# A change to a kernel

A Trainium2 kernel in raw Bass. Each change is traced through the code before it is run; then its result is given, and at the end why.

## The inputs

From the reference program:

~~~python
D_MODEL = 2048
BATCH = 1
SEQ = 256
DEPTH = 1
N_MIXERS = 2
N_A_LAYERS = (DEPTH + N_MIXERS - 1) // N_MIXERS
N_B_LAYERS = DEPTH // N_MIXERS
HGRN_EXPAND = 128
HGRN_HEADS = D_MODEL // HGRN_EXPAND
HGRN_KEY_DIM = HGRN_HEADS * HGRN_EXPAND
HGRN_HEAD_V = D_MODEL // HGRN_HEADS
CHUNK = 64
CONV_WIDTH = 3
FFN_DIM = 5632
EPS = 1e-6
HEAD_DIM = 128
SB_HEADS = D_MODEL // (2 * HEAD_DIM)
GDN_HEADS = D_MODEL // (2 * HEAD_DIM)
SB_WIDTH = SB_HEADS * HEAD_DIM
GDN_WIDTH = GDN_HEADS * HEAD_DIM
D_MIX = SB_WIDTH + GDN_WIDTH
N_IN = 3 * SB_WIDTH + 4 * GDN_WIDTH + 2 * GDN_HEADS
SB_BLOCK = 128
SHORT_CONV = 4
N_MEM = 256
X_HEADS = 4
X_HEAD_DIM = 128
X_WIDTH = X_HEADS * X_HEAD_DIM
D_FF = (11 * D_MODEL) // 4
FFN_CONV = 3
_drawn_inputs = setup_inputs
def setup_inputs(seed=0):
    out = dict(first_inputs(seed))
    for name, value in second_inputs(seed + 1).items():
        if name != "x":
            out[name + "_2"] = value
    return out
def setup_inputs(seed=0):
    import zlib
    import numpy as np
    out = dict(_drawn_inputs(seed))
    spreads = {}
    factors = {'hgrn_gnorm': 3.05,
     'norm_post_mix': 3.175,
     'norm_pre_ffn': 3.008,
     'norm_post_ffn': 4.327,
     'mix_norm_2': 5.502,
     'gdn_norm_2': 8.0,
     'xattn_norm_2': 8.0,
     'mem_norm_2': 8.0,
     'ffn_norm_2': 6.218,
     'ffn_conv_bias_2': 6.364,
     'final_norm_2': 2.807}
    for name, (base, spread) in spreads.items():
        noise = np.random.default_rng([zlib.crc32(name.encode()), seed]).standard_normal(out[name].shape)
        drawn = base * np.exp(spread * noise) if base else spread * noise
        out[name] = __import__('jax').numpy.asarray(drawn.astype(out[name].dtype))
    for name, factor in factors.items():
        out[name] = (out[name] * factor).astype(out[name].dtype)
    return out
~~~

## The kernel

This version passes the check below. Parts that the changes do not touch are left out, as marked.

~~~python
from contextlib import ExitStack
import numpy as np
import concourse.bass as bass
from concourse import mybir
F32 = mybir.dt.float32
F32R = mybir.dt.float32r
U8 = mybir.dt.uint8
ALU = mybir.AluOpType
ACT = mybir.ActivationFunctionType
AXX = mybir.AxisListType.X
P = 128
T = 256
# ... lines 13 to 15 left out
FT = F // P
# ... lines 17 to 21 left out
LEVELS = 7
# ... lines 23 to 26 left out
VEC_AT, VEC_N = {}, 0
# ... lines 28 to 33 left out
STREAM = [("hg", HG_GROUPS * 4), ("hgout", 8 * 4), ("up1", UP_GROUPS * 4), ("down1", 8 * DOWN_BLOCKS),
          ("mix", 28 * 4), ("mixout", 8 * 4), ("xk", 2 * 4), ("xq", 2 * 4), ("xv", 2 * 4), ("xo", 8 * 1),
          ("up2", UP_GROUPS * 4), ("down2", 8 * DOWN_BLOCKS)]
RING = [(name, n // 2 if name == "xk" else n) for name, n in STREAM]
GROUPS = {"hg": 40, "hgout": 8, "up1": 44, "down1": 4, "mix": 28, "mixout": 8, "xk": 1, "xq": 2, "xv": 2,
          "xo": 4, "up2": 44, "down2": 4}
# ... lines 40 to 48 left out
class Steps:
    def __init__(self, sem, names):
        self.sem, self.names, self.n = sem, names, len(names)
    def count(self, name, turn=0):
        return self.n * turn + self.names.index(name) + 2
    def before(self, turn):
        return self.n * turn + 1
class Marks:
    def __init__(self, sem, names):
        self.sem, self.names = sem, names
    def count(self, name):
        return self.names.index(name) + 1
# ... lines 61 to 63 left out
def pause(n):
    for _ in range(n):
        yield
# ... lines 67 to 71 left out
def names(text):
    return text.split()
def build(nc, xT, memT, stream, tail, vecs, gates, consts, masks, outT):
    ctx = ExitStack()
    with ctx:
        def sb(name, shape, dt=F32, stack=None):
            return (stack or ctx).enter_context(nc.sbuf_tensor(name, shape, dt))
        def sem(name):
            return ctx.enter_context(nc.semaphore(name))
# ... lines 81 to 87 left out
        msk = sb("msk", [P, LEVELS, P], U8)
# ... lines 89 to 95 left out
        ident, ones, row_ge, row_le = (cst[:, c, :] for c in range(4))
# ... lines 97 to 108 left out
            xf = sb("xf", [P, DT, T], F32, st)
        with ExitStack() as st:
            os_ = sb("os_", [P, DT, 2 * T], F32R, st)
            hin = sb("hin", [P, 2, 5, 2 * T], F32, st)
# ... lines 113 to 120 stand in the diff
            sqh = sb("sqh", [P, 2 * T], F32R, st)[:]
            sql = sb("sql", [P, 2 * T], F32R, st)[:]
            ones_r = sb("ones_r", [P, P], F32R, st)[:]
            AD = sb("AD", [P, 4, P], F32, st)
            AO = sb("AO", [P, 2, 2, P], F32, st)
        with ExitStack() as st:
# ... lines 127 to 143 left out
            with ExitStack() as st2:
# ... lines 145 to 153 left out
                NLT = sb("NLT", [P, 4, P], F32, st2)
                ATr = sb("ATr", [P, 4, P], F32, st2)
                Tm = sb("Tm", [P, 4, P], F32, st2)
                TT = sb("TT", [P, 4, P], F32, st2)
                Z = sb("Z", [P, 4, P], F32, st2)
# ... lines 159 to 183 left out
        ps = ctx.enter_context(nc.psum_tensor("ps", [P, 4, 512], F32))
# ... lines 185 to 201 left out
        nV += [f"n7_{w}" for w in ("add0", "add1", "add2", "lo0", "lo1", "lo2", "lo3")]
        norm_act = Steps(sem("norm_act"), nA)
        norm_vec = Steps(sem("norm_vec"), nV)
        norm_pe = Steps(sem("norm_pe"), nP)
        act_names = {
            "n1": "h0 h1 w0 h2 h3 h4 h5 w1 h6 h7 h8 h9 w2 h10 h11 h12 h13 w3 h14 h15 sq0 sq1 sq2 sq3 sq4 sq5 sq6 sq7 r rr",
# ... lines 208 to 211 left out
        vec_names = {
            "n1": "w0 l0 w1 l1 w2 l2 w3 l3 xc0 xc1 xc2 xc3 xc4 xc5 xc6 xc7 s2 s1 rc",
            "n2": "g0 g1 s2 s1 rc g2 g30 g3", "n4": "s2 s1 rc",
            "n3": "x00 x01 x10 x11 l00 l01 l02 lo0 x20 x21 l10 l11 l12 lo1 x30 x31 l20 l21 l22 lo2 l30 l31 l32 lo3 s2 s1 rc",
            "n5": "x00 x01 x10 x11 l00 l01 l02 lo0 x20 x21 l10 l11 l12 lo1 x30 x31 l20 l21 l22 lo2 l30 l31 l32 lo3 s2 s1 rc",
            "n8": "lo0 lo1 lo2 s2 s1 rc lo3", "n10": "lo0 lo1 lo2 s2 s1 rc lo3",
            "n12": "p1 p2 s0 c0 o00 o01 o02 s1 c1 o10 o11 o12"}
# ... lines 219 to 221 left out
        NA = {n: Marks(sem(f"act_{n}"), names(t)) for n, t in act_names.items()}
        NV = {n: Marks(sem(f"vec_{n}"), names(t)) for n, t in vec_names.items()}
        NP = {n: Marks(sem(f"pe_{n}"), names(t)) for n, t in pe_names.items()}
# ... lines 225 to 235 stand in the diff
        summed = sem("summed")
        copies_begun = sem("copies_begun")
        early_in, early_scaled, early_made, early_kept = (sem(f"early_{w}") for w in ("in", "scaled", "made", "kept"))
        zeros_set = sem("zeros_set")
        gate_in, neg_in, gpad_set, mem_out = sem("gate_in"), sem("neg_in"), sem("gpad_set"), sem("mem_out")
        gt_act = Steps(sem("gt_act"), names("tlh beta abs ea e l egc egt"))
        gt_vec = Steps(sem("gt_vec"), names("tll half sum a sp g cum tot bgc"))
        gt_pe = Steps(sem("gt_pe"), names("both lg cum"))
        sb_act = Steps(sem("sb_act"), names("abs e l sph w hi"))
        sb_vec = Steps(sem("sb_vec"), names("zm sp spl w0 w lo"))
        sb_pe = Steps(sem("sb_pe"), names("z cs o"))
        gd_act_in = Steps(sem("gd_act_in"), names("silu sqk"))
        gd_act = Steps(sem("gd_act"), names(
            "ln r qe dt sz y1 vb kbe ktl y2 y3 y4 y5 y6 u0 nw"))
        gd_act_out = Steps(sem("gd_act_out"), names("vn osq oln or"))
        gd_vec_in = Steps(sem("gd_vec_in"), names("q0 q1 q2 q3 k0 k1 k2 k3 gbm bbm v0 v1 v2 v3"))
        gd_vec = Steps(sem("gd_vec"), names(
            "d k q Tm TT nl0 nl tt0 at0 at qd t0 t1 tt1 t2 tt2 t3 tt3 t4 tt4 t5 tt5 tt6 S"))
        gd_pool = Steps(sem("gd_pool"), names("z1 z2 z3 z4 z5 z6"))
        gd_vec_out = Steps(sem("gd_vec_out"), names("og os hi lo"))
        gd_pe = Steps(sem("gd_pe"), names(
            "ssq rows kk y0 tr y1 z1 y2 z2 y3 z3 y4 z4 y5 z5 y6 z6 uw S"))
        gd_pe_out = Steps(sem("gd_pe_out"), names("vn o os"))
        xa_act = Steps(sem("xa_act"), names("e0 e1 t0 t1 hi0 hi1"))
        xa_vec = Steps(sem("xa_vec"), names("mx0 nmx0 mx1 nmx1 rs0 p0 rs1 p1 lo0 lo1"))
        xa_pe = Steps(sem("xa_pe"), names("z0 z1 pt0 pt1 o0 o1"))
        hg_exp = sem("hg_exp")
        hg_set = sem("hg_set")
        mlp_vec = [Steps(sem(f"mlp_vec{k}"), names(
            "a00 a01 a10 a11 a20 a21 b00 b01 b10 b11 b20 b21 mul hi lo")) for k in range(2)]
        mlp_act = [Steps(sem(f"mlp_act{k}"), names("silu")) for k in range(2)]
# ... lines 267 to 310 left out
        def factor(s, c=None):
            return rc[:, NORMS.index(s)] if c is None else rc[:, NORMS.index(s), c:c + 1]
        def weigh_tokens(c, b, q, src, kt, par, start, stop):
            w = slice(q * 256, (q + 1) * 256)
# ... lines 315 to 318 left out
        def multiply(pe, lap, k, group, par, src, kb, first, last, side=None, norm=None,
# ... lines 320 to 326 left out
            elif norm in ("n3", "n5"):
                pe.wait_ge(NV[norm].sem, NV[norm].count(f"l{kb}0"))
            elif norm is not None:
                pe.wait_ge(NV[norm].sem, NV[norm].count(f"lo{kb}"))
            pe.wait_ge(lo_ready, SLOTS * r + b + 1 + SLOTS)
            for n in range(2):
                for q in range(4):
                    kt = 4 * kb + q
                    start, stop = kt == 4 * first, kt == 4 * last + 3
# ... lines 336 to 347 left out
                if side is not None:
                    next(side, None)
        def weigh_wide(pe, lap, k, group, par, src, kts, start, stop, marks, side):
# ... lines 351 to 354 left out
            for c in range(2):
                out = acc[:, 2 * par + c, :].rearrange("p (s n) -> p s n", s=2)
                for q, kt in enumerate(kts):
                    w = slice(kt % 4 * 256, (kt % 4 + 1) * 256)
# ... lines 359 to 363 left out
                    if q == len(kts) - 1 and marks:
                        if c == 1:
                            mm.then_inc(blk_used, 2)
                        elif stop:
                            mm.then_inc(chunk_done, 1)
                    if side is not None and q % 2:
# ... lines 370 to 376 left out
        def wide_product(eng, what, name, src, kbs, phase, mid, end, side=None, ready=None, held=False):
            lap = BLOCK_AT[name] // SLOTS
            first = 24 if phase else 0
            for f in range(4):
                grp = f + (4 if phase else 0)
                group = GROUP_AT[name] + grp
                for i in range(2 * len(kbs)):
# ... lines 384 to 387 left out
                    if what == "pe":
                        if i % 2 == 0:
                            kb = kbs[i // 2]
                            if ready is not None:
                                ready(eng, kb)
                            steps = side
                            if side is None:
# ... lines 395 to 398 left out
                    if i == 1 and f and side is None:
# ... lines 400 to 408 left out
                    if i % 2 and side is not None:
# ... lines 410 to 414 left out
                    if i % 2 == 0 and side is not None:
# ... lines 416 to 425 left out
        def last_factor(act, c):
# ... lines 427 to 429 left out
            nc.scalar.activation(lnr[:, c * P:(c + 1) * P], ident, ACT.Copy,
                                 scale=factor("n12", c)).then_inc(NA["n12"].sem, 1)
        def last_pairs(pe):
# ... lines 433 to 435 left out
            def tiles_of(kb, c, b, terms, last):
                out = acc[:, 2 * par + c, :].rearrange("p (s n) -> p s n", s=2)
                for q in range(4):
                    w, kt = slice(q * 256, (q + 1) * 256), 4 * kb + q
                    for term in terms:
                        t0 = (T if term == "low" else 0) + c * P
                        weights = wlo if term == "rest" else whi
                        mm = nc.tensor.matmul(out, acts[:, kt, t0:t0 + P], weights[:, b:b + 2, w], start=False,
                                              stop=last and q == 3 and term == terms[-1])
# ... lines 445 to 463 left out
        def last_row(pe, c):
            pe.wait_ge(NA["n12"].sem, NA["n12"].count(f"r{c}"))
            pe.wait_ge(NA["n12"].sem, NA["n12"].count("hi2"))
            nc.tensor.matmul(ps[:, c, 0:P], factor("n12", c).broadcast_to([P, P]), ident, start=True,
# ... lines 468 to 535 left out
        def square(act, s, f, c, src):
            n = NORMS.index(s)
            if f:
                last = {"n1": f"sq{2 * f + c - 2}", "n4": f"sq{f - 1}{c}"}
                act.wait_ge(NA[s].sem, NA[s].count(last.get(s, f"sq{f - 1}")))
# ... lines 541 to 555 left out
        def total(dve, s, last="sq3"):
            n = NORMS.index(s)
            dve.wait_ge(NA[s].sem, NA[s].count(last))
# ... lines 559 to 567 left out
        def broadcast(pe, s, bank):
            pe.wait_ge(NA[s].sem, NA[s].count("r"))
            for c in range(2):
                mm = nc.tensor.matmul(ps[:, bank, c * P:(c + 1) * P], factor(s, c).broadcast_to([P, P]), ident,
# ... lines 572 to 578 left out
        def turn_tensor(pe, s, f, ready):
# ... lines 580 to 584 left out
            for c in range(2):
                ready(pe, f, c)
                for j in range(4):
                    mm = nc.tensor.transpose(feature_rows(4 * f + j)[:, c * P:(c + 1) * P],
                                             x[:, f, c, j * P:(j + 1) * P], ident)
# ... lines 590 to 639 left out
        def tail_tensor(pe, s, name):
# ... lines 641 to 643 left out
            pe.wait_ge(NV[s].sem, NV[s].count("lo2"))
# ... lines 645 to 744 left out
        def opening_tensor(pe, s):
# ... lines 746 to 750 left out
            pe.wait_ge(NV[s].sem, NV[s].count("lo2"))
# ... lines 752 to 799 left out
        def piece(p):
            return slice(p * BLK // 2, (p + 1) * BLK // 2)
# ... lines 802 to 854 left out
        def first_turn(pe, u):
# ... lines 856 to 861 left out
            for j in range(4):
                mm = nc.tensor.transpose(ps[:, u % 4, j * P:(j + 1) * P], xf[:, 4 * f + j, c * P:(c + 1) * P], ident)
# ... lines 864 to 900 left out
        def first_vector(dve):
# ... lines 902 to 915 left out
            nc.vector.tensor_copy(msk[:].rearrange("p l n -> p (l n)"),
                                  KQ[:].rearrange("p a b -> p (a b)")[:, 0:LEVELS * P])
# ... lines 918 to 954 left out
        def memory_tensor(pe):
# ... lines 956 to 963 left out
            for c in range(2):
                mm = nc.tensor.matmul(ps[:, 2, T + 2 * c:T + 2 * c + 2], rm[:, c * P:(c + 1) * P], ident[:, 0:2],
                                      start=True, stop=True)
            mm.then_inc(norm_pe.sem, 1)
        def memory_vector(dve):
            yield from pause(10)
            for k, (to, at_, last) in enumerate(((0, 4, 1), (8, 12, 3), (0, 8, 3))):
                dve.wait_ge(norm_act.sem, norm_act.count(f"n7_sq{last}"))
# ... lines 972 to 986 left out
        def product(eng, what, name, dest=None, src=None, side=None, norm=None):
            lap, g0 = BLOCK_AT[name] // SLOTS, GROUP_AT[name]
            for k in range(4 * GROUPS[name]):
                grp, kb = divmod(k, 4)
                par = (g0 + grp) % 2
                if what == "act":
                    round_hi(eng, lap, k + AHEAD)
                    if side is not None:
# ... lines 995 to 997 left out
                elif what == "dve":
                    take_lo(eng, lap, k + AHEAD)
                    if side is not None:
                        next(side, None)
                    if kb == 3:
# ... lines 1003 to 1010 left out
                        elif name == "xq":
# ... lines 1012 to 1021 left out
            if side is not None:
                drain(side)
        def halves(ap, h):
            return ap.rearrange("p d (n u h) -> p d n u h", u=2, h=h)
        def keys(h):
# ... lines 1027 to 1037 stand in the diff
            fine = blockwise(lv - 1)
            return nc.vector.tensor_tensor(blockwise(lv), fine[:, :, 0::2], fine[:, :, 1::2], ALU.mult)
        def hg_vector_in(dve, turn, par):
            n = hin[:, par]
            yield from pause(18)
            dve.wait_ge(hg_act_in.sem, hg_act_in.count("sig", turn))
            nc.vector.tensor_tensor(n[:, 3], n[:, 3], sig[:, 3], ALU.mult).then_inc(hg_vec_in.sem, 1)
            for d in range(2):
                for h in range(2):
                    ins = nc.vector.tensor_scalar(
                        sig[:, d, h * T:(h + 1) * T], sig[:, d, h * T:(h + 1) * T],
                        oml[:, d, bass.ds(2 * turn + h, 1)], lb[:, d, bass.ds(2 * turn + h, 1)],
                        ALU.mult, ALU.add)
            ins.then_inc(hg_vec_in.sem, 1)
        def hg_vector(dve, turn, par, last=False):
            n = hin[:, par]
            dve.wait_ge(hg_pe.sem, hg_pe.before(turn))
            dve.wait_ge(hg_vec_in.sem, hg_vec_in.count("f", turn))
            nc.vector.tensor_tensor(qs[:], n[:, 2], sig[:, 2], ALU.mult).then_inc(hg_vec.sem, 1)
            nc.vector.tensor_scalar(KQ[:, 0:4:3, :], sig[:, 0:2, :], -1.0, 1.0, ALU.mult,
                                    ALU.add).then_inc(hg_vec.sem, 1)
            yield
            dve.wait_ge(hg_vec.sem, hg_vec.count("q", turn))
            nc.vector.tensor_tensor(KQ[:, 1], qs[:], sig[:, 1], ALU.mult).then_inc(hg_vec.sem, 1)
            nc.vector.tensor_tensor(KQ[:, 2], qs[:], sig[:, 0], ALU.mult).then_inc(hg_vec.sem, 1)
            dve.wait_ge(hg_vec.sem, hg_vec.count("k", turn))
            nc.vector.tensor_tensor(n[:, 2], KQ[:, 0], KQ[:, 3], ALU.add).then_inc(hg_vec.sem, 1)
            yield
            whole_blocks(1).then_inc(hg_vec.sem, 1)
            yield from pause(2)
            for lv in range(LEVELS):
                h = 1 << lv
# ... lines 1070 to 1085 stand in the diff
            nc.vector.tensor_tensor(sql, out_sq, sqh.bitcast(F32),
                                    ALU.subtract).then_inc(hg_vec_out.sem, 1)
        def hg_vector_gain(dve, turn, par, steps=6):
            n = hin[:, par]
            yield from pause(steps)
            dve.wait_ge(hg_act_out.sem, hg_act_out.count("or", turn))
# ... lines 1092 to 1098 left out
            dst = os_[:, bass.ds(2 * turn, 2), :]
# ... lines 1100 to 1103 left out
        def merge(dve, turn, lv):
            dve.wait_ge(hg_pe.sem, hg_pe.count(f"g{lv}", turn))
            if lv == 0:
                dve.wait_ge(hg_act.sem, hg_act.count("ad", turn))
            else:
                dve.wait_ge(hg_vec.sem, hg_vec.count(f"c{lv - 1}", turn))
# ... lines 1110 to 1116 stand in the diff
            nc.scalar.activation(sig[:], hin[:, par, 0:4], ACT.Sigmoid).then_inc(hg_act_in.sem, 1)
        def hg_scalar(act, turn, par, last=False):
            yield from pause(3)
            act.wait_ge(hg_pe.sem, hg_pe.count("diag", turn))
            nc.scalar.activation(AD[:].rearrange("p a b -> p (a b)"), ps[:, 1, :], ACT.Copy).then_inc(hg_act.sem, 1)
            yield from pause(12 if last else 16)
            act.wait_ge(hg_pe.sem, hg_pe.count("l128", turn))
            nc.scalar.activation(AO[:].rearrange("p d h b -> p (d h b)"), ps[:, 0, :], ACT.Copy).then_inc(hg_act.sem, 1)
        def hg_scalar_out(act, turn, par):
            yield
            act.wait_ge(hg_pe_out.sem, hg_pe_out.count("pv", turn))
            nc.scalar.activation(out_sq, ps[:, 0, :], ACT.Square).then_inc(hg_act_out.sem, 1)
            nc.scalar.activation(sqh, ps[:, 0, :], ACT.Square).then_inc(hg_act_out.sem, 1)
            yield from pause(3)
            act.wait_ge(hg_pe_out.sem, hg_pe_out.count("ssq", turn))
# ... lines 1132 to 1137 stand in the diff
            pe.wait_ge(hg_vec.sem, hg_vec.before(turn))
            pe.wait_ge(hg_vec.sem, hg_vec.count("ks", turn))
            for s in range(0, 2 * T, 32):
                w = slice(s, s + 32)
                mm = nc.tensor.matmul(ps[s % P:s % P + 32, 1, w], n[:, 2, w], qs[:, w], start=True, stop=True)
            mm.then_inc(hg_pe.sem, 1)
            pe.wait_ge(hg_pool.sem, hg_pool.count("q0", turn))
            for s in range(0, 2 * T, 32):
# ... lines 1146 to 1171 stand in the diff
                    b0, b1 = (2 * h + d) * P, (2 * h + 1 - d) * P
                    mm = nc.tensor.matmul(ps[:, 0, (2 * d + h) * P:(2 * d + h + 1) * P],
                                          KQ[:, 3 * d, b0:b0 + P], KQ[:, 2 - d, b1:b1 + P],
                                          start=True, stop=True)
            mm.then_inc(hg_pe.sem, 1)
        def half_of(ap, lv, u):
            return ap.rearrange("p (n u h) -> p n u h", u=2, h=64 >> lv)[:, :, u, :]
        def hg_tensor_out(pe, turn, par, last=False):
            yield
            pe.wait_ge(hg_vec.sem, hg_vec.count("c6", turn))
# ... lines 1182 to 1191 left out
            yield from pause(7 if last else 5)
# ... lines 1193 to 1195 left out
        def hg_stage(eng, what, turn_expr, par, side, norm=False):
            lap, g = BLOCK_AT["hg"] // SLOTS + 5 * turn_expr, GROUP_AT["hg"] + 5 * turn_expr
            for k in range(20):
# ... lines 1199 to 1210 left out
                elif what == "dve":
# ... lines 1212 to 1214 left out
                    if kb == 3:
                        if norm and grp == 0:
                            sum_halves(eng, g, gp, 0, 0)
                        elif grp == 4:
# ... lines 1219 to 1223 left out
                elif norm and k < 4:
# ... lines 1225 to 1229 left out
        def hg_all(eng, what, take_in, attend, put_out, finish=None):
# ... lines 1231 to 1249 left out
            def last_turn():
                if what == "act":
                    yield from slots(24 * n, last_head(), put_out(eng, 6, 0))
                elif what == "dve":
# ... lines 1254 to 1269 left out
            elif what == "act":
# ... lines 1271 to 1340 left out
        def gate_tensor(pe):
# ... lines 1342 to 1352 left out
            for c in range(2):
                mm = nc.tensor.transpose(ps[:, 3, 16 * c:16 * c + 16], joint[:, c * P:(c + 1) * P],
                                         ident[0:16, 0:16])
# ... lines 1356 to 1363 left out
        def mix_stage(eng, what, first, groups, dest, side):
            for k in range(4 * groups):
# ... lines 1366 to 1373 left out
                elif what == "dve":
# ... lines 1375 to 1463 left out
        def col(a):
            return slice(a * P, (a + 1) * P)
# ... lines 1466 to 1513 left out
        def gd_vector(dve, t, par):
            flat = "p a b -> p (a b)"
            dve.wait_ge(gd_pe.sem, gd_pe.count("rows", t))
            for h in range(2):
                for c in range(2):
                    ins = nc.vector.tensor_scalar(DTr[:, 2 * h + c, :], ps[:, 2, col(2 * h + c)],
# ... lines 1520 to 1527 left out
            nc.vector.tensor_copy(Tm[:], ident.unsqueeze(1).broadcast_to([P, 4, P])).then_inc(gd_vec.sem, 1)
            nc.vector.tensor_copy(TT[:], ident.unsqueeze(1).broadcast_to([P, 4, P])).then_inc(gd_vec.sem, 1)
# ... lines 1530 to 1532 left out
            nc.vector.tensor_tensor(NLT[:].rearrange(flat), ps[:, 0, :], DTr[:].rearrange(flat),
                                    ALU.mult).then_inc(gd_vec.sem, 1)
            dve.wait_ge(gd_vec.sem, gd_vec.count("nl0", t))
            nc.vector.tensor_tensor(NLT[:].rearrange(flat), NLT[:].rearrange(flat), ps[:, 3, :],
                                    ALU.mult).then_inc(gd_vec.sem, 1)
            dve.wait_ge(gd_vec.sem, gd_vec.count("nl", t))
            keep(TT, 0, 1, t, NLT[:].rearrange(flat))
# ... lines 1540 to 1544 left out
            q1 = gy[:, 0].rearrange("p (h c n) -> p h c n", h=2, c=2)[:, :, 1, :]
            nc.vector.tensor_tensor(qd[:], qd[:], q1, ALU.mult).then_inc(gd_vec.sem, 1)
            yield
            dve.wait_ge(gd_pe.sem, gd_pe.count("y0", t))
            dve.wait_ge(gd_vec.sem, gd_vec.count("Tm", t))
            keep(Tm, 0, 0, t, ps[:, 0, :])
            yield
            for lv in range(1, LEVELS):
                dve.wait_ge(gd_pe.sem, gd_pe.count(f"z{lv}", t))
                if lv < LEVELS - 1:
                    dve.wait_ge(gd_vec.sem, gd_vec.count(f"t{lv - 1}", t))
                    keep(Tm, lv, 0, t, ps[:, 1, :])
# ... lines 1557 to 1563 left out
        def keep(to, lv, u, t, src):
            nc.vector.sem_inc(copies_begun, 1)
            nc.vector.copy_predicated(
                half4(to[:].rearrange("p a b -> p (a b)"), lv, u),
                half_of(msk[:, LEVELS - 1 - lv, :], LEVELS - 1 - lv, u).unsqueeze(1).broadcast_to(
# ... lines 1569 to 1572 left out
        o_sq, o_rms, o_out = (b[:].rearrange("p a b -> p (a b)") for b in (NLT, Tm, Z))
# ... lines 1574 to 1595 left out
        def gd_scalar(act, t, par):
# ... lines 1597 to 1612 left out
            for lv in range(1, LEVELS):
                act.wait_ge(gd_pe.sem, gd_pe.count(f"y{lv}", t))
                nc.scalar.activation(half4(Z[:].rearrange(flat), lv, 0), half4(ps[:, 0, :], lv, 0),
                                     ACT.Copy).then_inc(gd_act.sem, 1)
                if lv == 1:
                    for h in range(2):
                        for c in range(2):
                            ins = nc.scalar.activation(vb[:, 2 * h + c, :], ps[:, 3, col(2 * h + c)], ACT.Copy,
                                                       scale=gts[:, c, 2 * t + h:2 * t + h + 1])
                    ins.then_inc(gd_act.sem, 1)
                    for h in range(2):
                        ins = nc.scalar.activation(kbe[:, h, :], ps[:, 2, col(2 * h + 1)], ACT.Copy,
                                                   scale=gt2[:, 5, 1, 2 * t + h:2 * t + h + 1])
                    ins.then_inc(gd_act.sem, 1)
                    for h in range(2):
                        ins = nc.scalar.activation(ktl[:, h, :], ps[:, 2, col(2 * h)], ACT.Copy,
# ... lines 1629 to 1640 left out
            nc.scalar.activation(o_sq, ps[:, 0, :], ACT.Square).then_inc(gd_act_out.sem, 1)
            yield
            act.wait_ge(gd_pe_out.sem, gd_pe_out.count("os", t))
            nc.scalar.activation(o_rms, ps[:, 1, :], ACT.Ln, bias=EPS, scale=1.0 / P).then_inc(gd_act_out.sem, 1)
# ... lines 1645 to 1650 stand in the diff
                pe.wait_ge(sb_vec.sem, sb_vec.count("lo", 3))
            else:
                pe.wait_ge(gd_vec_out.sem, gd_vec_out.count("og", t - 1))
            for b in range(2):
# ... lines 1655 to 1657 left out
            for a in range(4):
                nc.tensor.matmul(ps[:, 2, col(a)], gbm[:, a, :], row_le, start=True, stop=True)
                mm = nc.tensor.matmul(ps[:, 3, col(a)], bbm[:, a, :], ident, start=True, stop=True)
# ... lines 1661 to 1663 left out
            for a in range(4):
                nc.tensor.matmul(ps[:, 0, col(a)], gy[:, 1, col(a)], gy[:, 1, col(a)], start=True, stop=True)
            pe.wait_ge(gd_vec.sem, gd_vec.count("q", t))
            for a in range(4):
                mm = nc.tensor.matmul(ps[:, 1, col(a)], gy[:, 1, col(a)], gy[:, 0, col(a)], start=True, stop=True)
# ... lines 1669 to 1677 stand in the diff
            for a in range(4):
                nc.tensor.transpose(ps[:, 2, col(a)], gy[:, 1, col(a)], ident)
                mm = nc.tensor.transpose(ps[:, 3, col(a)], gy[:, 2, col(a)], ident)
            mm.then_inc(gd_pe.sem, 1)
# ... lines 1682 to 1696 stand in the diff
            pe.wait_ge(gd_act.sem, gd_act.count("ktl", t))
            for h in range(2):
                nc.tensor.matmul(ps[:, 0, col(h)], TT[:, 2 * h, :], vb[:, 2 * h, :], start=True, stop=True)
                mm = nc.tensor.matmul(ps[:, 1, col(h)], kbe[:, h, :], TT[:, 2 * h + 1, :], start=True, stop=True)
# ... lines 1701 to 1703 left out
            for h in range(2):
                mm = nc.tensor.matmul(ps[:, 2, col(h)], ktl[:, h, :], u0[:, h, :], start=True, stop=True)
# ... lines 1706 to 1708 left out
            for h in range(2):
                nc.tensor.matmul(ps[:, 3, col(h)], TT[:, 2 * h + 1, :], vb[:, 2 * h + 1, :], start=True, stop=False)
                mm = nc.tensor.matmul(ps[:, 3, col(h)], nwT[:, h, :], Sm[:, h, :], start=False, stop=True)
# ... lines 1712 to 1714 left out
            for h in range(2):
                nc.tensor.matmul(ps[:, 0, col(2 * h)], u0[:, h, :], ATr[:, 2 * h, :], start=True, stop=True)
                nc.tensor.matmul(ps[:, 0, col(2 * h + 1)], vnw[:, h, :], ATr[:, 2 * h + 1, :], start=True, stop=False)
                mm = nc.tensor.matmul(ps[:, 0, col(2 * h + 1)], Sm[:, h, :], qd[:, h, :], start=False, stop=True)
# ... lines 1719 to 1722 left out
        def mix_all(eng, what, opening, gates_, attend, take_in, delta, memory):
# ... lines 1724 to 1742 left out
            elif what == "act":
# ... lines 1744 to 1752 left out
        def cross_tensor(pe):
            def scores(p):
                pe.wait_ge(evac, GROUP_AT["xq"] + p + 3)
                for h in (2 * p, 2 * p + 1):
                    for c in range(2):
                        mm = nc.tensor.matmul(ps[:, h, c * T:(c + 1) * T], xq[:, h, col(c)], kv[:, h, :],
                                              start=True, stop=True)
                mm.then_inc(xa_pe.sem, 1)
            def weights(p):
                pe.wait_ge(xa_vec.sem, xa_vec.count(f"p{p}"))
                for h in (2 * p, 2 * p + 1):
                    for c in range(2):
                        for b in range(2):
                            mm = nc.tensor.transpose(ps[:, h, c * T + b * P:c * T + (b + 1) * P],
                                                     pr[:, 2 * h + b, col(c)], ident)
# ... lines 1768 to 1794 left out
        def cross_outputs_vector(dve, p):
            dve.wait_ge(xa_act.sem, xa_act.count(f"hi{p}"))
            w = slice(2 * p, 2 * p + 2)
# ... lines 1798 to 1822 left out
        def cross_vector(dve):
            def maxima(p):
                w = slice(4 * p, 4 * p + 4)
# ... lines 1826 to 1831 left out
            def weights(p):
                w = slice(4 * p, 4 * p + 4)
# ... lines 1834 to 1886 left out
        def cross_out(pe, side):
# ... lines 1888 to 1893 left out
            pe.wait_ge(xa_vec.sem, xa_vec.count("lo1"))
# ... lines 1895 to 1900 left out
        def mlp(eng, what, which, opening):
            name, cname = ("up1", "conv1") if which == 0 else ("up2", "conv2")
# ... lines 1903 to 1909 left out
            def pass_(i, side, begun):
                lap, g = lap0 + 2 * i, g0 + 2 * i
                for k in range(8):
                    part, kb = divmod(k, 4)
                    if what == "act":
                        if k or not begun:
                            round_hi(eng, lap, k + AHEAD)
                        if side is not None:
# ... lines 1918 to 1925 left out
                    elif what == "dve":
                        if k or not begun:
                            take_lo(eng, lap, k + AHEAD)
                        if side is not None:
# ... lines 1930 to 1932 left out
                        if kb == 3:
# ... lines 1934 to 1939 left out
                            for tap in range(3):
                                for t in range(2):
                                    y, src = cy[:, 2 * part + t, :], cin[:, 2 * part + t, tap:tap + T]
                                    col = VEC_AT[cname] + (FT * part + 2 * i + t) * 4
                                    if tap == 0:
                                        ins = nc.vector.tensor_scalar(
                                            y, src, vec[:, bass.ds(col, 1)], vec[:, bass.ds(col + 3, 1)],
                                            ALU.mult, ALU.add)
                                    else:
                                        eng.wait_ge(va.sem, va.count(f"{w}{tap - 1}{t}", i))
                                        ins = nc.vector.scalar_tensor_tensor(
                                            y, src, vec[:, bass.ds(col + tap, 1)], y, ALU.mult, ALU.add)
                                    ins.then_inc(va.sem, 1)
                    else:
                        if side is not None and which == 0 and k == 4:
# ... lines 1955 to 1957 left out
                if what == "dve":
# ... lines 1959 to 1962 left out
                    dst = acts[:, bass.ds(2 * i, 2), :]
# ... lines 1964 to 1977 left out
        def stream_block(name, p):
# ... lines 1979 to 1981 left out
            elif name in ("down1", "down2"):
                f, i = divmod(p, 2 * DOWN_BLOCKS)
                p = (2 * f + i % 2) * DOWN_BLOCKS + i // 2
            elif name == "xk":
                p += 12
            elif name == "xq":
# ... lines 1988 to 1991 left out
        def _(sp):
# ... lines 1993 to 1997 left out
            for f in range(4):
                for p in range(2):
                    t = slice(4 * f + 2 * p, 4 * f + 2 * p + 2)
# ... lines 2001 to 2005 left out
            for name, count in RING:
                lap, host = BLOCK_AT[name] // SLOTS, HOST_AT[name] // SLOTS
                if name in ("hg", "up1", "mix", "up2"):
# ... lines 2009 to 2024 left out
        def _(act):
# ... lines 2026 to 2031 left out
            for s in (norm_act, hg_act_in, hg_act, hg_act_out, *mlp_act, gt_act, sb_act, gd_act_in, gd_act, gd_act_out, xa_act):
# ... lines 2033 to 2036 left out
            passage_scalar(act, "n3", "up1", "pre_ffn")
# ... lines 2038 to 2061 left out
        def _(dve):
            nc.vector.memset(KM[:, 0, 0:P], 0.0).then_inc(zeros_set, 1)
            for s in (norm_vec, hg_vec_in, hg_vec, hg_vec_out, *mlp_vec, gt_vec, sb_vec, gd_vec_in, gd_vec, gd_vec_out, xa_vec):
# ... lines 2065 to 2069 left out
            passage_vector(dve, "n3", "n2", "up1", "pre_ffn")
# ... lines 2071 to 2089 left out
        def _(pe):
            for s in (norm_pe, hg_pe, hg_pe_out, gt_pe, sb_pe, gd_pe, gd_pe_out, xa_pe):
# ... lines 2092 to 2094 left out
            for _ in range(8):
                nc.tensor.matmul(ps[:, 3, 0:P], KM[:, 0, 0:P], KM[:, 0, 0:P], start=True, stop=True)
# ... lines 2097 to 2116 left out
        def _(pool):
            pool.sem_inc(hg_pool.sem, 1)
            pool.sem_inc(gd_pool.sem, 1)
            pool.wait_ge(x_in[3], 16)
            pool.dma_start(KQ[:].rearrange("p a b -> p (a b)")[:, 0:LEVELS * P], masks).then_inc(mask_in, 16)
            taps = VEC_AT["conv1"]
            pool.dma_start(vec[:, taps:VEC_N], vecs[:, taps:VEC_N]).then_inc(taps_in, 16)
            for turn in range(8):
# ... lines 2125 to 2136 stand in the diff
                row = memr[0:1, 0:DT // 2, :].rearrange("p a t -> p (a t)")
                with nc.allow_non_contiguous_dma("one element of a gain at a time"):
                    pool.dma_start(row.rearrange("p (t k) -> p t k", t=DT),
                                   vecs[:, g:g + DT].rearrange("k t -> t k").unsqueeze(0)).then_inc(row_in, 16)
# ... lines 2141 to 2148 left out
            for t in range(4):
# ... lines 2150 to 2152 left out
                for lv in range(1, LEVELS):
# ... lines 2154 to 2156 left out
                    elif lv > 1:
                        pool.wait_ge(gd_pe.sem, gd_pe.count(f"z{lv - 1}", t))
                    nc.gpsimd.tensor_copy(half4(Z[:].rearrange("p a b -> p (a b)"), lv, 1),
# ... lines 2160 to 2162 left out
def blocks(w, order=None):
    k, n = w.shape
    a = w.reshape(k // 512, 4, P, n // 256, 256).transpose(3, 0, 2, 1, 4)
    if order is not None:
# ... lines 2167 to 2171 left out
def lay_out(i):
# ... lines 2173 to 2207 left out
    masks = np.zeros((P, LEVELS, P), f32)
    for lv in range(LEVELS):
# ... lines 2210 to 2231 left out
~~~

## The check

Each version is built for the chip and then run in the instruction-level simulator with its race detector on. The run must end, and the outputs must be finite and agree with the reference within bounds. A version can fail by a data race, a semaphore race, a deadlock, NaN or inf, wrong values, a read of memory that it has not written, or a refusal by the build. The simulator fills memory that was never written with NaN and refuses most reads of bytes that still belong to an earlier tile.

## Change 1, to the kernel above

~~~diff
--- before.py
+++ after.py
@@ -113,8 +113,8 @@
             sig = sb("sig", [P, 4, 2 * T], F32, st)
             qs = sb("qs", [P, 2 * T], F32, st)
             KQ = sb("KQ", [P, 4, 2 * T], F32, st)
-            W = sb("W", [P, LEVELS - 1, 2, T], F32, st)
-            KM = sb("KM", [P, 2, 2 * T], F32, st)
+            W = sb("W", [P, 4 * T], F32, st)
+            KM = sb("KM", [P, 6, 2 * T], F32, st)
             out_sq = sb("out_sq", [P, 2 * T], F32, st)[:]
             with ExitStack() as st2:
                 out_rms = sb("out_rms", [P, 2 * T], F32, st2)[:]
@@ -225,11 +225,11 @@
         hg_act = Steps(sem("hg_act"), names("ad ao"))
         hg_act_in = Steps(sem("hg_act_in"), names("sig"))
         hg_vec_in = Steps(sem("hg_vec_in"), names("g f"))
-        hg_pool = Steps(sem("hg_pool"), names("k0 q0 k1 k2 k3 k4 k5 k6"))
+        hg_pool = Steps(sem("hg_pool"), names("k0 q0 k1 q1 k2 q2 k3 k4 q4 k5 q5 k6"))
         hg_act_out = Steps(sem("hg_act_out"), names("osq sqh oln or"))
         hg_vec = Steps(sem("hg_vec"), names(
-            "q k qb qf ks w1 lo1 up1 c0 w2 lo2 up2 c1 w3 lo3 up3 c2 w4 lo4 up4 c3 w5 "
-            "lo5 up5 c4 w6 lo6 up6 c5 lo7 up7 c6"))
+            "q k qb qf ks w1 lo1 up1 c0 w2 lo2 up2 w3 lo3 up3 w4 lo4 up4 c1 c2 w5 "
+            "lo5 up5 c3 w6 lo6 up6 lo7 up7 c4 c5 c6"))
         hg_vec_out = Steps(sem("hg_vec_out"), names("sql og os hi lo"))
         hg_pe = Steps(sem("hg_pe"), names("diag g0 g1 g2 g3 g4 g5 g6 l128"))
         hg_pe_out = Steps(sem("hg_pe_out"), names("pv ssq"))
@@ -1027,11 +1027,16 @@
             return bass.AP(KQ[:].tensor, 0, [(8 * T, P), (2 * h, T // h), (6 * T + h, 2), (1, h)])
         def queries(s, h):
             return bass.AP(KQ[:].tensor, 2 * T + s, [(8 * T, P), (2 * h, 16 // h), (2 * T + h, 2), (1, h)])
-        pairs_of_queries = bass.AP(KQ[:].tensor, 2 * T, [(8 * T, P), (2, T), (2 * T + 1, 2)])
+        def all_queries(h):
+            return bass.AP(KQ[:].tensor, 2 * T, [(8 * T, P), (2 * h, T // h), (2 * T + h, 2), (1, h)])
+        key_at, query_at = (0, 2, 4, 6, 0, 2, 4), (1, 3, 5, None, 1, 3, None)
+        level_bank = (3, 2, 3, 1, 2, 3, 1)
+        def gathered(i):
+            return KM[:, i] if i < 6 else sig[:, 2]
         def blockwise(lv):
             if lv == 0:
                 return sig[:, 0:2, :]
-            return W[:, lv - 1, :, 0:2 * T >> lv]
+            return W[:, 4 * T - (8 * T >> lv):4 * T - (4 * T >> lv)].rearrange("p (d n) -> p d n", d=2)
         def sibling(lv, u):
             return blockwise(lv)[:, :, 1 - u::2].unsqueeze(3).broadcast_to([P, 2, T >> lv, 1 << lv])
         def whole_blocks(lv):
@@ -1070,16 +1075,24 @@
                 lower, upper = halves(KQ[:, 0:2], h)[:, :, :, 0, :], halves(KQ[:, 2:4], h)[:, :, :, 1, :]
                 if lv:
                     dve.wait_ge(hg_vec.sem, hg_vec.count(f"w{lv}", turn))
-                dve.wait_ge(hg_pe.sem, hg_pe.count(f"g{lv}", turn))
+                if lv in (0, 3, 6):
+                    dve.wait_ge(hg_pe.sem, hg_pe.count(f"g{lv}", turn))
+                else:
+                    dve.wait_ge(hg_pool.sem, hg_pool.count(f"q{lv}", turn))
                 nc.vector.tensor_tensor(lower, lower, sibling(lv, 0), ALU.mult).then_inc(hg_vec.sem, 1)
                 nc.vector.tensor_tensor(upper, upper, sibling(lv, 1), ALU.mult).then_inc(hg_vec.sem, 1)
-                merge(dve, turn, lv)
+                if lv in (0, 3, 6):
+                    merge(dve, turn, (0, 1, 4)[lv // 3])
                 if not last or lv % 2:
                     yield
+                if lv in (3, 4, 6):
+                    merge(dve, turn, {3: 2, 4: 3, 6: 5}[lv])
                 if lv + 2 < LEVELS:
                     dve.wait_ge(hg_vec.sem, hg_vec.count(f"w{lv + 1}", turn))
                     whole_blocks(lv + 2).then_inc(hg_vec.sem, 1)
-                yield
+                if not last or lv < 6:
+                    yield
+            merge(dve, turn, 6)
         def hg_vector_low(dve, turn):
             yield from pause(2)
             dve.wait_ge(hg_act_out.sem, hg_act_out.count("sqh", turn))
@@ -1110,7 +1123,7 @@
             dve.sem_inc(copies_begun, 1)
             nc.vector.copy_predicated(
                 AD[:], msk[:, LEVELS - 1 - lv, :].unsqueeze(1).broadcast_to([P, 4, P]),
-                ps[:, 3 - lv % 2, :].rearrange("p (a b) -> p a b", a=4)).then_inc(hg_vec.sem, 1)
+                ps[:, level_bank[lv], :].rearrange("p (a b) -> p a b", a=4)).then_inc(hg_vec.sem, 1)
         def hg_scalar_in(act, turn, par):
             yield from pause(16)
             act.wait_ge(evac, GROUP_AT["hg"] + 5 * turn + 3 + 3)
@@ -1132,6 +1145,21 @@
             nc.scalar.activation(out_rms, ps[:, 2, :], ACT.Ln, bias=EPS, scale=1.0 / P).then_inc(hg_act_out.sem, 1)
             act.wait_ge(hg_act_out.sem, hg_act_out.count("oln", turn))
             nc.scalar.activation(out_rms, out_rms, ACT.Exp, scale=-0.5).then_inc(hg_act_out.sem, 1)
+        def hg_level(lv):
+            size = min(64, max(32, 1 << lv))
+            for s in range(0, 2 * T, size):
+                w = slice(s, s + size)
+                side = s // size % 2
+                n = w if lv < 5 else slice(s - size, s) if side else slice(s + size, s + 2 * size)
+                if query_at[lv] is not None:
+                    moving = gathered(query_at[lv])[:, n]
+                elif lv < 5:
+                    moving = queries(s, 1 << lv)
+                else:
+                    moving = KQ[:, 2 - side, n]
+                mm = nc.tensor.matmul(ps[s % P:s % P + size, level_bank[lv], n], gathered(key_at[lv])[:, w], moving,
+                                      start=True, stop=True)
+            mm.then_inc(hg_pe.sem, 1)
         def hg_tensor(pe, turn, par, last=False):
             n = hin[:, par]
             yield from pause(6)
@@ -1146,26 +1174,19 @@
                 w = slice(s, s + 32)
                 mm = nc.tensor.matmul(ps[s % P:s % P + 32, 3, w], KM[:, 0, w], KM[:, 1, w], start=True, stop=True)
             mm.then_inc(hg_pe.sem, 1)
-            yield from pause(5 if last else 6)
-            for lv in range(1, LEVELS):
-                pe.wait_ge(hg_pool.sem, hg_pool.count(f"k{lv}", turn))
-                if lv >= 2:
-                    pe.wait_ge(hg_vec.sem, hg_vec.count(f"c{lv - 2}", turn))
-                elif turn:
-                    pe.wait_ge(hg_act_out.sem, hg_act_out.count("oln", turn - 1))
-                size = min(64, max(32, 1 << lv))
-                for s in range(0, 2 * T, size):
-                    w = slice(s, s + size)
-                    if lv < 5:
-                        n, moving = w, queries(s, 1 << lv)
-                    else:
-                        side = s // size % 2
-                        n = slice(s - size, s) if side else slice(s + size, s + 2 * size)
-                        moving = KQ[:, 2 - side, n]
-                    mm = nc.tensor.matmul(ps[s % P:s % P + size, 3 - lv % 2, n], KM[:, lv % 2, w], moving,
-                                          start=True, stop=True)
-                mm.then_inc(hg_pe.sem, 1)
-                yield from pause(3 if last else 4)
+            yield from pause(11 if last else 14)
+            pe.wait_ge(hg_pool.sem, hg_pool.count("k3", turn))
+            pe.wait_ge(hg_vec.sem, hg_vec.count("c0", turn))
+            if turn:
+                pe.wait_ge(hg_act_out.sem, hg_act_out.count("oln", turn - 1))
+            for lv in (1, 2, 3):
+                hg_level(lv)
+            yield from pause(9 if last else 12)
+            pe.wait_ge(hg_pool.sem, hg_pool.count("k6", turn))
+            pe.wait_ge(hg_vec.sem, hg_vec.count("c3", turn))
+            for lv in (4, 5, 6):
+                hg_level(lv)
+            yield from pause(3 if last else 4)
             pe.wait_ge(hg_vec.sem, hg_vec.count("up7", turn))
             for d in range(2):
                 for h in range(2):
@@ -1645,6 +1666,12 @@
             act.wait_ge(gd_act_out.sem, gd_act_out.count("oln", t))
             nc.scalar.activation(o_rms, o_rms, ACT.Exp, scale=-0.5).then_inc(gd_act_out.sem, 1)
             yield
+        own_blocks = [(a, slice(s, s + 32)) for a in range(4) for s in range(0, P, 32)]
+        def right_blocks(lv):
+            return [(a, slice(s, s + (1 << lv))) for a in range(4) for s in range(1 << lv, P, 2 << lv)]
+        def sibling_block(w, h):
+            s = w.start - h if w.start // h % 2 else w.start + h
+            return slice(s, s + h)
         def gd_tensor(pe, t, par):
             pe.wait_ge(gd_act_in.sem, gd_act_in.count("sqk", t))
             if t == 0:
@@ -1669,9 +1696,9 @@
             mm.then_inc(gd_pe.sem, 1)
             yield from pause(2)
             pe.wait_ge(gd_vec.sem, gd_vec.count("nl", t))
-            for a in range(4):
-                mm = nc.tensor.matmul(half_of(ps[:, 0, col(a)], LEVELS - 1, 0), NLT[:, a, :],
-                                      half_of(ident, LEVELS - 1, 0), start=True, stop=True)
+            for a, w in own_blocks:
+                mm = nc.tensor.matmul(half_of(ps[w, 0, col(a)][:, w], LEVELS - 1, 0), NLT[:, a, w],
+                                      half_of(ident[:, w], LEVELS - 1, 0), start=True, stop=True)
             mm.then_inc(gd_pe.sem, 1)
             yield
             pe.wait_ge(gd_act.sem, gd_act.count("qe", t))
@@ -1682,15 +1709,20 @@
             yield
             for lv in range(1, LEVELS):
                 pe.wait_ge(gd_vec.sem, gd_vec.count(f"t{lv - 1}", t))
-                for a in range(4):
-                    mm = nc.tensor.matmul(half_of(ps[:, 0, col(a)], LEVELS - 1 - lv, 0), NLT[:, a, :],
-                                          half_of(Tm[:, a, :], LEVELS - 1 - lv, 0), start=True, stop=True)
+                for a, w in own_blocks if lv < 5 else right_blocks(lv):
+                    if lv < 5:
+                        out, moving = (half_of(b, LEVELS - 1 - lv, 0) for b in (ps[w, 0, col(a)][:, w], Tm[:, a, w]))
+                    else:
+                        n = slice(w.start - (1 << lv), w.start)
+                        out, moving = ps[w, 0, col(a)][:, n], Tm[:, a, n]
+                    mm = nc.tensor.matmul(out, NLT[:, a, w], moving, start=True, stop=True)
                 mm.then_inc(gd_pe.sem, 1)
                 yield
                 pe.wait_ge(gd_act.sem, gd_act.count(f"y{lv}", t))
                 pe.wait_ge(gd_pool.sem, gd_pool.count(f"z{lv}", t))
-                for a in range(4):
-                    mm = nc.tensor.matmul(ps[:, 1, col(a)], Z[:, a, :], Z[:, a, :], start=True, stop=True)
+                for a, w in own_blocks if lv < 6 else ((a, slice(s, s + 64)) for a in range(4) for s in (0, 64)):
+                    n = w if lv < 5 else sibling_block(w, 1 << lv)
+                    mm = nc.tensor.matmul(ps[w, 1, col(a)][:, n], Z[:, a, w], Z[:, a, n], start=True, stop=True)
                 mm.then_inc(gd_pe.sem, 1)
                 yield
             pe.wait_ge(gd_vec.sem, gd_vec.count(f"tt{LEVELS - 1}", t))
@@ -2125,12 +2157,14 @@
                 for lv in range(LEVELS):
                     pool.wait_ge(hg_vec.sem, hg_vec.count(f"up{lv}" if lv else "k", turn))
                     nc.gpsimd.tensor_copy(
-                        KM[:, lv % 2].rearrange("p (n u h) -> p n u h", u=2, h=1 << lv),
+                        gathered(key_at[lv]).rearrange("p (n u h) -> p n u h", u=2, h=1 << lv),
                         keys(1 << lv)).then_inc(hg_pool.sem, 1)
-                    if lv == 0:
-                        pool.wait_ge(hg_vec.sem, hg_vec.count("qf", turn))
-                        nc.gpsimd.tensor_copy(KM[:, 1].rearrange("p (n u) -> p n u", u=2),
-                                              pairs_of_queries).then_inc(hg_pool.sem, 1)
+                    if lv not in (3, 6):
+                        if lv == 0:
+                            pool.wait_ge(hg_vec.sem, hg_vec.count("qf", turn))
+                        nc.gpsimd.tensor_copy(
+                            gathered(query_at[lv]).rearrange("p (n u h) -> p n u h", u=2, h=1 << lv),
+                            all_queries(1 << lv)).then_inc(hg_pool.sem, 1)
             for k, (name, gain) in enumerate((("hgout", "post_mix"), ("down1", "post_ffn"))):
                 pool.wait_ge(evac, GROUP_AT[name] + 2)
                 g = VEC_AT[gain]
~~~

### Trace

**Step 1. Hunks in order.**
- Buffers: `W` goes from 12288 B to 4096 B per partition, and `KM` from 4096 B to 12288 B. The sum is unchanged.
- Names: `hg_pool` gets 12 names, and `hg_vec` reorders its merges.
- Helpers: `all_queries`, `key_at`, `query_at`, `level_bank`, `gathered` (index 6 is `sig[:, 2]`), and a packed `blockwise`.
- `hg_vector`: new waits (`g` at levels 0, 3, 6, otherwise `q`) and delayed merges.
- `merge`: reads bank `level_bank[lv]`.
- `hg_level` and `hg_tensor`: two bursts, levels 1-3 and 4-6, in banks 2, 3, 1.
- `gd_tensor`: y and z products are restricted to blocks of banks 0 and 1.
- Pool loop: gathers keys and, except at levels 3 and 6, queries.

**Step 2. Packed `W`.** T is 256. Level 1 takes columns 0:512, level 2 takes 512:768, level 3 takes 768:896, and level 6 takes 992:1008. With d=2 each part has 2T>>lv elements: 256 at level 1 and 8 at level 6. `whole_blocks` is called up to level 6. No ranges overlap and none passes 1024.

**Step 3. Do the `Steps` names match the issue order?** DVE issues q k qb qf ks w1, then lo1 up1 c0 w2; lo2 up2 w3; lo3 up3 w4; lo4 up4 c1, c2 w5; lo5 up5, c3 w6; lo6 up6; lo7 up7 c4, c5, c6. That is the new string, with 32 names as before. Pool issues k0 q0 k1 q1 k2 q2 k3 k4 q4 k5 q5 k6, which is also the string.

**Step 4. Can DVE scale `KQ` under a reader?** Levels 1, 2, 4, 5 wait for `q{lv}`. The PE then reads only gathered copies, because `query_at[lv]` is not None there. Levels 3 and 6 read `KQ` directly through `queries` and `KQ[:, 2 - side, n]`, and DVE waits for `g3` and `g6`. For DVE's own read-after-write, `q{lv}` follows Pool's wait on `up{lv}`, and `g3` follows `k3`, which follows `up3`. The next turn's writes follow `hg_pe.before(turn)`, which covers l128.

**Step 5. Gathered addresses.** `all_queries(h)` starts at 2T with steps 2h, 2T+h, 1. So u=0 takes KQ[1]'s lower halves and u=1 takes KQ[2]'s upper halves. At level 5, side 0 uses columns s+32 onwards, the upper half, from KQ[2]; the old `KQ[:, 2 - side, n]` gave the same. At h=1 it equals `pairs_of_queries`. The largest offset stays below 8T.

**Step 6. Slot reuse.** Level 4 rewrites slots 0 and 1 after `up4`, and DVE waited `g3` before `up4`, so level 0's reads are done. Level 5 rewrites 2 and 3, and level 6 rewrites 4, behind the same wait. The next turn's level 0 waits `k`, which follows DVE's wait on `g6`, so levels 4 to 6 are finished.

**Step 7. `sig[:, 2]` as level 3's key slot.** The Pool write waits `up3`, later than `q`, the read of `sig[:, 2]`. The next writer is the sigmoid over `sig[:]`, guarded in `hg_scalar_in` only by `evac` of the stage's fourth group. Could it overtake level 3? Counting one side step per DVE block, `hg_vector` reaches level 3 in step 11 and `merge(3)` in step 14, both after waiting `g3`. The fourth group closes at block 15, whose side step is 16. Its evacuation therefore follows the wait on `g3`. The increment line and the side alignment in `hg_all` are left out; `hg_vector_in`'s pause of 18 and the ACT pause of 16 agree with this count. The printed lines show no overtaking.

**Step 8. PSUM banks.** Diagonal products use bank 1 and level 0 uses bank 3. Burst one waits `c0`, which waited for `ad` (bank 1 copied) and read bank 3. Bank 2 is covered by `oln` of the previous turn. DVE's next merge comes after its wait on `g3`, so it does not read while the burst writes. Burst two waits `c3`; c1, c2, c3 have read banks 2, 3, 1. Merge 4 follows the wait on `g6`. The next turn's diagonal waits `ks`, a cumulative count past c6. `hg_tensor_out` waits `c6` before its products. The Trainium skill's PSUM page makes an overlap of engines on one bank and quadrant an error; none is left here.

**Step 9. Deadlock.** The PE's old g3 position was step 13+4+4=21; the new one is 7+14=21. g6 was 33 and is 21+12=33, and l128 is 37 in both. In the last turn they are 18, 27 and 30 in both. Burst one needs up3 (DVE step 9) and c0 (step 5). Burst two needs up6 (step 15) and c3 (step 14). DVE waits g3 at step 11 and g6 at step 17, as formerly. In the last turn DVE reaches up3 at step 8, waits g3 at 9, issues c3 at 11 and up6 at 12, and waits g6 at 14. No need points forward in a ring.

**Step 10. Unwritten PSUM in merges.** Small blocks leave other columns of banks 1-3 stale. `first_turn` transposes four 128-column pieces into bank `u % 4`, so all four banks have been written. The predicate selects only written blocks.

**Step 11. gd y products.** For lv 0-4, each 32-column stationary `NLT[:, a, w]` writes partitions w and the left halves of the columns in w. Starts are 0, 32, 64, 96, legal column tiles. Level 5 writes rows 32:64 and 96:128 with columns 0:32 and 64:96. Level 6 writes rows 64:128 with columns 0:64. ACT still copies all partitions of those columns into `Z`, stale rows included. Does stale data enter z? z for a right row is the sum over k of `TT[k, i]` times Y[k, j]. `TT` starts as `ident` and is changed only through masks, so outside the block it is exactly zero. The stale values are the finite full-width kk products or earlier y. Zero times finite adds nothing.

**Step 12. gd z products.** Levels 1-4 write 32×32 diagonal blocks, which hold both triangles that `keep` selects. Level 5 pairs w with its sibling: w=0:32 gives columns 32:64 and w=32:64 gives 0:32. Level 6 uses 0:64 against 64:128 and the reverse. On the transpose side Y adds to the sum only in rows where `TT[:, n]` is nonzero, and those rows were written. Semaphore increments remain one per product group, on the last matmul.

**Step 13. Layout.** `KM` starts 8192 B earlier, but the pair of buffers covers the same bytes. The initial memset of `KM[:, 0, 0:P]` lies behind `os_`'s 32 KiB, while `xf` takes 16 KiB of the stack's base, so no collision appears. Uses in later stacks are left out.

**Step 14. Weighing.** No fault was found. The riskiest new access is the level 3 key in `sig[:, 2]` against the next sigmoid, closed by DVE's wait on `g3` ahead of the fourth group's `evac`. The stale rows in `Z` come next, closed by the exact zeros of `TT`. The forecast is a pass.

Verdict before the run: it passes the check (chance of passing: 82 in 100).

### Result

The version passed the check. It also gave the right result on a Trainium2 chip.

## Why change 1 passed

A near version was refused by the build:

~~~text
AssertionError: ran out of SBUF while allocating tensor AO (dt.float32[128, 2, 2, 128]); need 2048B, have 1216B (base=228128, top=229344)
  line 2262, in kernel: build(nc, **args, outT=out)
  line 125, in build: AO = sb("AO", [P, 2, 2, P], F32, st)
  line 78, in sb: return (stack or ctx).enter_context(nc.sbuf_tensor(name, shape, dt))
~~~

From that version to this one (the hunks that bear on the fault; one other is left out):

~~~diff
--- before.py
+++ after.py
@@ -115,5 +115,5 @@
             KQ = sb("KQ", [P, 4, 2 * T], F32, st)
             W = sb("W", [P, 4 * T], F32, st)
-            KM = sb("KM", [P, 7, 2 * T], F32, st)
+            KM = sb("KM", [P, 6, 2 * T], F32, st)
             out_sq = sb("out_sq", [P, 2 * T], F32, st)[:]
             with ExitStack() as st2:
@@ -1032,4 +1032,6 @@
         key_at, query_at = (0, 2, 4, 6, 0, 2, 4), (1, 3, 5, None, 1, 3, None)
         level_bank = (3, 2, 3, 1, 2, 3, 1)
+        def gathered(i):
+            return KM[:, i] if i < 6 else sig[:, 2]
         def blockwise(lv):
             if lv == 0:
@@ -1151,10 +1153,10 @@
                 n = w if lv < 5 else slice(s - size, s) if side else slice(s + size, s + 2 * size)
                 if query_at[lv] is not None:
-                    moving = KM[:, query_at[lv], n]
+                    moving = gathered(query_at[lv])[:, n]
                 elif lv < 5:
                     moving = queries(s, 1 << lv)
                 else:
                     moving = KQ[:, 2 - side, n]
-                mm = nc.tensor.matmul(ps[s % P:s % P + size, level_bank[lv], n], KM[:, key_at[lv], w], moving,
+                mm = nc.tensor.matmul(ps[s % P:s % P + size, level_bank[lv], n], gathered(key_at[lv])[:, w], moving,
                                       start=True, stop=True)
             mm.then_inc(hg_pe.sem, 1)
@@ -2157,5 +2158,5 @@
                     pool.wait_ge(hg_vec.sem, hg_vec.count(f"up{lv}" if lv else "k", turn))
                     nc.gpsimd.tensor_copy(
-                        KM[:, key_at[lv]].rearrange("p (n u h) -> p n u h", u=2, h=1 << lv),
+                        gathered(key_at[lv]).rearrange("p (n u h) -> p n u h", u=2, h=1 << lv),
                         keys(1 << lv)).then_inc(hg_pool.sem, 1)
                     if lv not in (3, 6):
@@ -2163,5 +2164,5 @@
                             pool.wait_ge(hg_vec.sem, hg_vec.count("qf", turn))
                         nc.gpsimd.tensor_copy(
-                            KM[:, query_at[lv]].rearrange("p (n u h) -> p n u h", u=2, h=1 << lv),
+                            gathered(query_at[lv]).rearrange("p (n u h) -> p n u h", u=2, h=1 << lv),
                             all_queries(1 << lv)).then_inc(hg_pool.sem, 1)
             for k, (name, gain) in enumerate((("hgout", "post_mix"), ("down1", "post_ffn"))):
~~~

Space was a tight constraint, and the seven slots of gathered operands had to fit it. `key_at` and `query_at` use indices 0 to 6. `KM` as `[P, 7, 2 * T]` takes 14336 B per partition, and the build stopped at `AO`: 2048 B needed, 1216 B left (229344 - 228128), 832 B short. `KM = sb("KM", [P, 6, 2 * T], F32, st)` takes 12288 B. With `W` at 4096 B the pair totals 16384 B, exactly the old pair's size.

The operand of the seventh slot, the level 3 keys, goes to `sig[:, 2]` through `gathered`. Those bytes are free by then. Their reader, the `qs` product, is `q`, and Pool writes them only after `up3`. The level 3 products read them before `g3`. The next writer is the sigmoid over `sig[:]`, held by `act.wait_ge(evac, GROUP_AT["hg"] + 5 * turn + 3 + 3)`. DVE waits `g3` in its side step 11, before the fourth group's block 15, so that evacuation likely comes after the reads. The increment of `evac` and the interleaving are in left-out lines.

The code supplies the sizes and order; the message supplies the space limit. The passes in the simulator and on the chip agree with this order.

The trace in hindsight. Step 1's unchanged sum closes the space risk (12288 + 4096 = 4096 + 12288), and step 7 closes the borrowed slot. Step 7 rested on the left-out alignment in `hg_all` and the left-out `evac` increment. Step 13 left later stacks open. Steps 11 and 12 rested partly on the left-out remainder of `keep` and the left-out source of Pool's copy into `Z`. The result settles these doubts for the tested run: no race was reported, no stale product moved the values past the bounds, and the layout fitted. The chip also gave the right result.

To carry over. When gathered operands outgrow their buffer and one borrows a slice of another tensor, add up the bytes of the resized buffers, then find the slice's last reader before the loan and the wait that holds its next writer until the borrowed reads are done.
